# Activation transposes moved from TensorE through PSUM to DMA transposes on the sync queue, with a two-slot staging buffer

A Trainium2 kernel in raw Bass for eight cores, reviewed for correctness before it was run.

## The reference

~~~python
import jax, jax.numpy as jnp
from jax import lax
import numpy as np
D_MODEL = 1024
BATCH = 8
SEQ = 2048
DEPTH = 1
DEC_BATCH = 128
DEC_SEQ = 8
PAST_LEN = 16384
PAGE_SIZE = 128
MIX_WIDTH = D_MODEL
CONV_DIM = MIX_WIDTH // 2
CONV_GROUPS = 8
CONV_K = 3
HEADS_B = 8
HEAD_DIM_B = (MIX_WIDTH - CONV_DIM) // HEADS_B
CHUNK_DIM = HEADS_B * HEAD_DIM_B
CHUNK = 128
D_FF = ((8 * D_MODEL // 3 + 127) // 128) * 128
PLE_DIM = 256
IN_COLS = 3 * CONV_DIM + 2 * CHUNK_DIM
EPS = 1e-6
kernel_name = "hymba_conv_gmlp_macaron_step"
def rmsnorm(x, g):
    xf = x.astype(jnp.float32)
    y = xf * lax.rsqrt(jnp.mean(xf * xf, axis=-1, keepdims=True) + EPS)
    return (y * g.astype(jnp.float32)).astype(x.dtype)
def swiglu(x, w_gate, w_up, w_down):
    return (jax.nn.silu(x @ w_gate) * (x @ w_up)) @ w_down
def causal_dwconv(prev, z, w):
    L = z.shape[1]
    full = jnp.concatenate([prev, z], axis=1)
    y = sum(w[k] * full[:, k:k + L] for k in range(CONV_K))
    return y, full[:, full.shape[1] - (CONV_K - 1):]
def chunk_spatial_mix(v, w_s, b_s):
    B, L, H, D = v.shape
    n_chunks = -(-L // CHUNK)
    pad = n_chunks * CHUNK - L
    vp = jnp.pad(v, ((0, 0), (0, pad), (0, 0), (0, 0))).reshape(B, n_chunks, CHUNK, H, D)
    causal = jnp.tril(jnp.ones((CHUNK, CHUNK), dtype=bool))
    wm = jnp.where(causal[None], w_s, jnp.zeros_like(w_s))
    out = jnp.einsum('hts,bcshd->bcthd', wm, vp) + b_s.T[None, None, :, :, None]
    return out.reshape(B, n_chunks * CHUNK, H, D)[:, :L]
def layer(x, p_emb, conv_prev,
          ffn1_pre_g, ffn1_post_g, ffn1_w_gate, ffn1_w_up, ffn1_w_down,
          mix_pre_g, mix_post_g, w_in, conv_w, v_norm_g, w_s, b_s, out_g_a, out_g_b, w_out,
          ffn2_pre_g, ffn2_post_g, ffn2_w_gate, ffn2_w_up, ffn2_w_down,
          ple_w_gate, ple_w_proj, ple_post_g):
    B, L, _ = x.shape
    h = x + 0.5 * rmsnorm(swiglu(rmsnorm(x, ffn1_pre_g), ffn1_w_gate, ffn1_w_up, ffn1_w_down), ffn1_post_g)
    n = rmsnorm(h, mix_pre_g)
    proj = n @ w_in
    o = 0
    b_a = proj[..., o:o + CONV_DIM]; o += CONV_DIM
    c_a = proj[..., o:o + CONV_DIM]; o += CONV_DIM
    h_a = proj[..., o:o + CONV_DIM]; o += CONV_DIM
    u = proj[..., o:o + CHUNK_DIM]; o += CHUNK_DIM
    v = proj[..., o:o + CHUNK_DIM]
    conv_out, new_conv = causal_dwconv(conv_prev, c_a * h_a, conv_w)
    y_a = b_a * conv_out
    v_n = rmsnorm(v.reshape(B, L, HEADS_B, HEAD_DIM_B), v_norm_g)
    mixed = chunk_spatial_mix(v_n, w_s, b_s)
    y_b = (u.reshape(B, L, HEADS_B, HEAD_DIM_B) * mixed).reshape(B, L, CHUNK_DIM)
    n_cur = ((L - 1) % CHUNK) + 1
    v_cur = v_n[:, L - n_cur:]
    y = jnp.concatenate([rmsnorm(y_a, out_g_a), rmsnorm(y_b, out_g_b)], axis=-1) @ w_out
    h = h + rmsnorm(y, mix_post_g)
    h = h + 0.5 * rmsnorm(swiglu(rmsnorm(h, ffn2_pre_g), ffn2_w_gate, ffn2_w_up, ffn2_w_down), ffn2_post_g)
    gate = jax.nn.sigmoid(h @ ple_w_gate)
    h = h + rmsnorm(gate * (p_emb @ ple_w_proj), ple_post_g)
    return h, new_conv, v_cur
def setup_inputs(seed: int = 0) -> dict:
    key = jax.random.key(seed)
    ks = iter(jax.random.split(key, 40))
    f32 = jnp.float32
    def nrm(shape, scale):
        return jax.random.normal(next(ks), shape, f32) * scale
    def gain(shape):
        return 1.0 + 0.05 * jax.random.normal(next(ks), shape, f32)
    d = {}
    d["x_prompt"] = nrm((BATCH, SEQ, D_MODEL), 1.0)
    d["x_sample"] = nrm((DEC_BATCH, DEC_SEQ, D_MODEL), 1.0)
    d["p_prompt"] = nrm((DEPTH, BATCH, SEQ, PLE_DIM), 1.0)
    d["p_sample"] = nrm((DEPTH, DEC_BATCH, DEC_SEQ, PLE_DIM), 1.0)
    d["state_conv"] = nrm((DEPTH, DEC_BATCH, CONV_K - 1, CONV_DIM), 1.0)
    d["ffn1_pre_g"] = gain((DEPTH, D_MODEL))
    d["ffn1_post_g"] = gain((DEPTH, D_MODEL))
    d["ffn1_w_gate"] = nrm((DEPTH, D_MODEL, D_FF), D_MODEL ** -0.5)
    d["ffn1_w_up"] = nrm((DEPTH, D_MODEL, D_FF), D_MODEL ** -0.5)
    d["ffn1_w_down"] = nrm((DEPTH, D_FF, D_MODEL), D_FF ** -0.5)
    d["mix_pre_g"] = gain((DEPTH, D_MODEL))
    d["mix_post_g"] = gain((DEPTH, D_MODEL))
    d["w_in"] = nrm((DEPTH, D_MODEL, IN_COLS), D_MODEL ** -0.5)
    d["conv_w"] = nrm((DEPTH, CONV_K, CONV_DIM), CONV_K ** -0.5)
    d["v_norm_g"] = gain((DEPTH, HEADS_B, HEAD_DIM_B))
    d["w_s"] = nrm((DEPTH, HEADS_B, CHUNK, CHUNK), CHUNK ** -0.5)
    d["b_s"] = 1.0 + nrm((DEPTH, HEADS_B, CHUNK), 0.1)
    d["out_g_a"] = gain((DEPTH, CONV_DIM))
    d["out_g_b"] = gain((DEPTH, CHUNK_DIM))
    d["w_out"] = nrm((DEPTH, MIX_WIDTH, D_MODEL), MIX_WIDTH ** -0.5)
    d["ffn2_pre_g"] = gain((DEPTH, D_MODEL))
    d["ffn2_post_g"] = gain((DEPTH, D_MODEL))
    d["ffn2_w_gate"] = nrm((DEPTH, D_MODEL, D_FF), D_MODEL ** -0.5)
    d["ffn2_w_up"] = nrm((DEPTH, D_MODEL, D_FF), D_MODEL ** -0.5)
    d["ffn2_w_down"] = nrm((DEPTH, D_FF, D_MODEL), D_FF ** -0.5)
    d["ple_w_gate"] = nrm((DEPTH, D_MODEL, D_MODEL), D_MODEL ** -0.5)
    d["ple_w_proj"] = nrm((DEPTH, PLE_DIM, D_MODEL), PLE_DIM ** -0.5)
    d["ple_post_g"] = gain((DEPTH, D_MODEL))
    return d
def reference(x_prompt, x_sample, p_prompt, p_sample, state_conv,
              ffn1_pre_g, ffn1_post_g, ffn1_w_gate, ffn1_w_up, ffn1_w_down,
              mix_pre_g, mix_post_g, w_in, conv_w, v_norm_g, w_s, b_s, out_g_a, out_g_b, w_out,
              ffn2_pre_g, ffn2_post_g, ffn2_w_gate, ffn2_w_up, ffn2_w_down,
              ple_w_gate, ple_w_proj, ple_post_g):
    hp, hs = x_prompt, x_sample
    conv_p_list, conv_s_list, vp_list, vs_list = [], [], [], []
    for i in range(DEPTH):
        w = (ffn1_pre_g[i], ffn1_post_g[i], ffn1_w_gate[i], ffn1_w_up[i], ffn1_w_down[i],
             mix_pre_g[i], mix_post_g[i], w_in[i], conv_w[i], v_norm_g[i], w_s[i], b_s[i],
             out_g_a[i], out_g_b[i], w_out[i],
             ffn2_pre_g[i], ffn2_post_g[i], ffn2_w_gate[i], ffn2_w_up[i], ffn2_w_down[i],
             ple_w_gate[i], ple_w_proj[i], ple_post_g[i])
        zeros_prev = jnp.zeros((hp.shape[0], CONV_K - 1, CONV_DIM), hp.dtype)
        hp, conv_p, v_p = layer(hp, p_prompt[i], zeros_prev, *w)
        hs, conv_s, v_s = layer(hs, p_sample[i], state_conv[i].astype(hs.dtype), *w)
        conv_p_list.append(conv_p)
        conv_s_list.append(conv_s)
        vp_list.append(v_p)
        vs_list.append(v_s)
    new_conv_prompt = jnp.stack(conv_p_list)
    new_conv_sample = jnp.stack(conv_s_list)
    chunk_v_prompt = jnp.stack(vp_list)
    chunk_v_sample = jnp.stack(vs_list)
    return (hp, hs, new_conv_prompt, new_conv_sample, chunk_v_prompt, chunk_v_sample)
~~~

## The kernel before

This version passed the check below.

~~~python
import numpy as np
import concourse.bass as bass
import concourse.mybir as mybir
from concourse.bass_utils import run_bass_kernel_spmd
F32 = mybir.dt.float32
BF16 = mybir.dt.bfloat16
AF = mybir.ActivationFunctionType
ALU = mybir.AluOpType
AX = mybir.AxisListType
NCORES = 8
D = 1024
FF = 2816
NFF = 22
SEQ = 2048
NSAMP = 128
NTOK = SEQ + NSAMP
WMAX = 1152
PLE = 256
EPS = 1e-6
NSLOT = 8
SLOT_EL = 4096
NFILL = 44
BIGF = 13824
G1PRE, G1POST, GMPRE, GMPOST, G2PRE, G2POST, GPLE = range(7)
NGAIN = 7
CW, CGV, CGA, CGB = 0, 12, 16, 20
NGC = 24
_COLLECT = None
_USED = None
class Ev:
    __slots__ = ("sem", "val", "key", "idx")
    def __init__(self, sem, val, key, idx=None):
        self.sem, self.val, self.key, self.idx = sem, val, key, idx
def _flat(evs, out):
    for e in evs:
        if e is None:
            continue
        if isinstance(e, (list, tuple)):
            _flat(e, out)
        else:
            out.append(e)
    return out
class Eng:
    def __init__(self, nc, e, name):
        self.e, self.name = e, name
        self.sem = nc.alloc_semaphore("sem_" + name)
        self.n = 0
        self.idx = 0
        self.seen = {}
    def wait(self, *evs):
        best = {}
        for ev in _flat(evs, []):
            if ev.key not in best or best[ev.key].val < ev.val:
                best[ev.key] = ev
        for ev in best.values():
            if self.seen.get(ev.key, 0) >= ev.val:
                continue
            self.e.wait_ge(ev.sem, ev.val)
            self.seen[ev.key] = ev.val
            if _COLLECT is not None and ev.idx is not None:
                _COLLECT.add((ev.key, ev.idx))
    def mark(self, ins):
        self.idx += 1
        if _USED is not None and (self.name, self.idx) not in _USED:
            return Ev(self.sem, self.n, self.name, self.idx)
        self.n += 1
        ins.then_inc(self.sem, 1)
        return Ev(self.sem, self.n, self.name, self.idx)
class DmaSem:
    def __init__(self, nc, name):
        self.sem = nc.alloc_semaphore(name)
        self.name = name
        self.n = 0
    def add(self, ins):
        self.n += 16
        ins.then_inc(self.sem, 16)
        return Ev(self.sem, self.n, self.name)
class Bank:
    def __init__(self, ap):
        self.t = ap
        self.free = []
class Pass:
    def __init__(self, idx, rows, tiles, sample):
        self.idx, self.rows, self.tiles, self.sample = idx, rows, tiles, sample
        self.nb = len(rows)
    def blocks(self, ti):
        c0, w = self.tiles[ti]
        return list(range(c0 // 128, (c0 + w) // 128))
PASSES = [
    Pass(0, [128 * b for b in range(8)] + [SEQ], [(0, 384), (384, 384), (768, 384)], 8),
    Pass(1, [1024 + 128 * b for b in range(8)], [(0, 512), (512, 512)], None),
]
def build_program():
    nc = bass.Bass("TRN2", target_bir_lowering=False)
    def din(name, shape):
        return nc.dram_tensor(name, list(shape), F32, kind="ExternalInput").ap()
    def dout(name, shape):
        return nc.dram_tensor(name, list(shape), F32, kind="ExternalOutput").ap()
    x_d = din("x", [NTOK, D])
    pT_d = din("pT", [128, 2, NTOK])
    sc_d = din("sc", [128, 4, 32])
    gain_d = din("gain", [NGAIN, D])
    gcol_d = din("gcol", [128, NGC])
    gv_d = din("gv", [1, 512])
    w_d = din("w", [NFILL, 128, SLOT_EL])
    wsT_d = din("wsT", [128, 8, 128])
    wsS_d = din("wsS", [128, 8, 8])
    bs_d = din("bs", [2, 4, 128])
    y_d = dout("y", [NTOK, D])
    ncp_d = dout("ncp", [128, 8])
    ncs_d = dout("ncs", [128, 128])
    cvp_d = dout("cvp", [128, 512])
    cvs_d = dout("cvs", [128, 512])
    SP = Eng(nc, nc.sync, "sp")
    PE = Eng(nc, nc.tensor, "pe")
    ACT = Eng(nc, nc.scalar, "act")
    DVE = Eng(nc, nc.vector, "dve")
    POOL = Eng(nc, nc.gpsimd, "pool")
    h_t = nc.alloc_sbuf_tensor("h", [128, 9, D], F32)
    nT_t = nc.alloc_sbuf_tensor("nT", [128, 8, WMAX], BF16)
    big_t = nc.alloc_sbuf_tensor("big", [128, 2 * BIGF], BF16)
    ring_t = nc.alloc_sbuf_tensor("ring", [128, NSLOT, SLOT_EL], BF16)
    gain_t = nc.alloc_sbuf_tensor("gains", [128, 3, D], F32)
    zsc_t = nc.alloc_sbuf_tensor("zsc", [128, 2, D], F32)
    sg_t = nc.alloc_sbuf_tensor("sg", [128, 2, 512], F32)
    ident_t = nc.alloc_sbuf_tensor("ident", [128, 128], BF16)
    ones_t = nc.alloc_sbuf_tensor("ones", [128, 128], BF16)
    wmT_t = nc.alloc_sbuf_tensor("wmT", [128, 8, 128], BF16)
    wmTs_t = nc.alloc_sbuf_tensor("wmTs", [128, 8, 128], BF16)
    bbc_t = nc.alloc_sbuf_tensor("bbc", [128, 4, 128], F32)
    gc_t = nc.alloc_sbuf_tensor("gc", [128, NGC], F32)
    st_t = nc.alloc_sbuf_tensor("st", [128, 16, 4], F32)
    sv_t = nc.alloc_sbuf_tensor("sv", [128, 4, 3, 8], F32)
    carry_t = nc.alloc_sbuf_tensor("carry", [128, 4, 2], F32)
    sct_t = nc.alloc_sbuf_tensor("sct", [128, 4, 32], F32)
    ncv_t = nc.alloc_sbuf_tensor("ncv", [128, 4, 32], F32)
    bigf = big_t[:].bitcast(F32)
    hmid = big_t[:, 0:NFF * WMAX].rearrange("p (j s) -> p j s", j=NFF)
    ZR, YAB, MIXO = 0, 4608, 9216
    pT_v = bigf[:, 12672:12672 + 1152].bitcast(BF16).rearrange("p (k s) -> p k s", k=2)
    def nb(b, j0):
        return hmid[:, j0:j0 + 8, b * 128:(b + 1) * 128]
    def nbx(i):
        o = 8192 + 512 * (i % 8)
        return bigf[:, o:o + 512].bitcast(BF16).rearrange("p (k s) -> p k s", k=8)
    def gb(b):
        return zsc_t[:, 0, :] if b == 8 else bigf[:, 1024 * b:1024 * (b + 1)]
    ps = [nc.alloc_psum_tensor("ps%d" % i, [128, 1024], F32) for i in range(4)]
    banks = [Bank(ps[i // 2][:, 512 * (i % 2):512 * (i % 2) + 512]) for i in range(8)]
    rot = {"all": 0, "pair": 0, "tp": 0}
    def get_bank():
        b = banks[rot["all"] % 8]
        rot["all"] += 1
        assert b.free is not None
        PE.wait(b.free)
        b.free = None
        return b
    def get_tp():
        b = banks[6 + rot["tp"] % 2]
        rot["tp"] += 1
        assert b.free is not None
        PE.wait(b.free)
        b.free = None
        return b
    def get_pair():
        i = rot["pair"] % 3
        rot["pair"] += 1
        lo, hi = banks[2 * i], banks[2 * i + 1]
        assert lo.free is not None and hi.free is not None
        PE.wait(lo.free, hi.free)
        lo.free = hi.free = None
        return ps[i], lo, hi
    def mm_group(out_ap, pairs, wait=None):
        PE.wait(wait)
        n = len(pairs)
        ins = None
        for i, (l, r) in enumerate(pairs):
            ins = nc.tensor.matmul(out_ap, l, r, start=(i == 0), stop=(i == n - 1))
        return PE.mark(ins)
    def act(wait, **kw):
        ACT.wait(wait)
        return ACT.mark(nc.scalar.activation(**kw))
    def stt(wait, out, in0, scalar, in1, op0=ALU.mult, op1=ALU.mult):
        DVE.wait(wait)
        return DVE.mark(nc.vector.scalar_tensor_tensor(out=out, in0=in0, scalar=scalar, in1=in1, op0=op0, op1=op1))
    def tt(wait, out, in0, in1, op):
        DVE.wait(wait)
        return DVE.mark(nc.vector.tensor_tensor(out=out, in0=in0, in1=in1, op=op))
    def copy_v(wait, out, in_):
        DVE.wait(wait)
        return DVE.mark(nc.vector.tensor_copy(out, in_))
    slot_sem = [DmaSem(nc, "slot%d" % i) for i in range(NSLOT)]
    slot_rel = [None] * NSLOT
    fill_ev = {}
    wr = {"issued": 0, "used": 0}
    MAXFLY = 3
    FULL, HALF = SLOT_EL, SLOT_EL // 2
    FILL_W = [FULL] * 16 + [HALF] + [FULL] * 5 + [FULL] * 2 + [FULL] * 16 + [HALF] + [FULL] * 2 + [HALF]
    assert len(FILL_W) == NFILL
    def issue_next():
        f = wr["issued"]
        if f >= 2 * NFILL:
            return
        s = f % NSLOT
        POOL.wait(slot_rel[s], fill_ev.get(f - MAXFLY))
        ev = None
        for o in range(0, FILL_W[f % NFILL], HALF):
            ev = slot_sem[s].add(nc.gpsimd.dma_start(out=ring_t[:, s, o:o + HALF], in_=w_d[f % NFILL, :, o:o + HALF]))
        fill_ev[f] = ev
        wr["issued"] += 1
    def release(f, ev):
        slot_rel[f % NSLOT] = ev
        issue_next()
    def next_fill():
        f = wr["used"]
        wr["used"] += 1
        return f, fill_ev[f]
    def slot(f, kw, n):
        return ring_t[:, f % NSLOT, 0:kw * n].rearrange("p (k n) -> p k n", k=kw)
    gain_sem = [DmaSem(nc, "gain%d" % i) for i in range(3)]
    gain_ev = {}
    def gain_load(i, wait=None):
        if i >= 2 * NGAIN:
            return
        SP.wait(wait)
        gain_ev[i] = gain_sem[i % 3].add(nc.sync.dma_start(
            out=gain_t[:, i % 3, :], in_=gain_d[i % NGAIN:i % NGAIN + 1, :].broadcast_to([128, D])))
    def gain(i):
        return gain_t[:, i % 3, :]
    st_n = {"i": 0}
    def rstd_of(src, junk, wait, n, c=1.0):
        e = st_n["i"] % 16
        st_n["i"] += 1
        s = st_t[:, e, :]
        e1 = act(wait, out=junk, in_=src, func=AF.Square, accum_out=s[:, 0:1])
        e2 = act([e1], out=s[:, 1:2], in_=s[:, 0:1], func=AF.Ln, bias=c * EPS, scale=c / n)
        e3 = act([e2], out=s[:, 2:3], in_=s[:, 1:2], func=AF.Exp, scale=-0.5)
        return s[:, 2:3], e3
    tq = []
    nT_ev = {}
    def queue_T(b, src, wait):
        tq.append((b, src, wait))
    def emit_T(bank_of, on_act=True):
        b, src, wait = tq.pop(0)
        bank = bank_of()
        o = bank.t.bitcast(BF16).rearrange("p (k s) -> p k s", k=8)
        PE.wait(wait, ev_ident)
        ins = None
        for k in range(8):
            ins = nc.tensor.transpose(o[:, k, :], src[:, k, :], ident_t[:])
        ev = PE.mark(ins)
        dst = nT_t[:, :, b * 128:(b + 1) * 128]
        if on_act:
            e = act([ev], out=dst, in_=o, func=AF.Copy)
        else:
            e = copy_v([ev], dst, o)
        bank.free = e
        nT_ev[b] = e
        return ev
    h_ev = {}
    def pre(b, gi, dst, junk_wait=None):
        r, e3 = rstd_of(h_t[:, b, :], dst, [h_ev[b], junk_wait], D)
        e = stt([e3, gain_ev[gi]], dst, h_t[:, b, :].rearrange("p (k s) -> p k s", k=8), r,
                gain(gi).rearrange("p (k s) -> p k s", k=8))
        return e
    pc = {"ev": None}
    def pchain(ins):
        pc["ev"] = POOL.mark(ins)
        POOL.wait(pc["ev"])
        return pc["ev"]
    identf = bigf[:, 5952:6080]
    mask_v = bigf[:, 5696:5824]
    mbd_v = bigf[:, 5824:5952]
    pchain(nc.gpsimd.memset(identf, 0.0))
    ev_if = pchain(nc.gpsimd.affine_select(out=identf, in_=identf, compare_op=ALU.not_equal, fill=1.0, base=0,
                                           pattern=[[-1, 128]], channel_multiplier=1))
    for _ in range(3):
        issue_next()
    h_sem = [DmaSem(nc, "h%d" % b) for b in range(9)]
    def x_load(P, b, wait=None):
        SP.wait(wait)
        h_ev[b] = h_sem[b].add(nc.sync.dma_start(out=h_t[:, b, :], in_=x_d[P.rows[b]:P.rows[b] + 128, :]))
    x_load(PASSES[0], 0)
    gain_load(0)
    for b in range(1, 9):
        x_load(PASSES[0], b)
    c_sem = DmaSem(nc, "consts")
    wst_v = bigf[:, 4608:5632].rearrange("p (h s) -> p h s", h=8)
    wss_v = bigf[:, 5632:5696].rearrange("p (h s) -> p h s", h=8)
    c_sem.add(nc.sync.dma_start(out=gc_t[:], in_=gcol_d))
    c_sem.add(nc.sync.dma_start(out=wst_v, in_=wsT_d))
    c_sem.add(nc.sync.dma_start(out=wss_v, in_=wsS_d))
    c_sem.add(nc.sync.dma_start(out=sct_t[:], in_=sc_d))
    for hf in range(2):
        ev_c = c_sem.add(nc.sync.dma_start(out=bbc_t[64 * hf:64 * hf + 64, :, :],
                                           in_=bs_d[hf:hf + 1, :, :].broadcast_to([64, 4, 128])))
    gain_load(1)
    gain_load(2)
    ev_ident = copy_v([ev_if], ident_t[:], identf)
    pchain(nc.gpsimd.memset(ones_t[:], 1.0 / 512.0))
    pchain(nc.gpsimd.memset(mask_v, 1.0))
    pchain(nc.gpsimd.affine_select(out=mask_v, in_=mask_v, compare_op=ALU.is_ge, fill=0.0, base=0,
                                   pattern=[[1, 128]], channel_multiplier=-1))
    mbd3 = mbd_v.rearrange("p (q s) -> p q s", q=16)
    pchain(nc.gpsimd.memset(mbd_v, 1.0))
    pchain(nc.gpsimd.affine_select(out=mbd3, in_=mbd3, compare_op=ALU.is_ge, fill=0.0, base=0,
                                   pattern=[[-8, 16], [0, 8]], channel_multiplier=1))
    pchain(nc.gpsimd.affine_select(out=mbd3, in_=mbd3, compare_op=ALU.is_ge, fill=0.0, base=7,
                                   pattern=[[8, 16], [0, 8]], channel_multiplier=-1))
    pchain(nc.gpsimd.affine_select(out=mbd_v, in_=mbd_v, compare_op=ALU.is_ge, fill=0.0, base=0,
                                   pattern=[[1, 128]], channel_multiplier=-1))
    ev_pc = pchain(nc.gpsimd.memset(carry_t[:], 0.0))
    while wr["issued"] < NSLOT:
        issue_next()
    const = {}
    def late_consts():
        const["wm"] = tt([ev_pc, ev_c], wmT_t[:], wst_v, mask_v.unsqueeze(1).broadcast_to([128, 8, 128]), ALU.mult)
        const["wms"] = tt([ev_pc, ev_c], wmTs_t[:].rearrange("p h (q t) -> p h q t", q=16),
                          wss_v.unsqueeze(2).broadcast_to([128, 8, 16, 8]),
                          mbd3.unsqueeze(1).broadcast_to([128, 8, 16, 8]), ALU.mult)
    def gcol(i):
        return gc_t[:, i:i + 1]
    sg_free = [None, None]
    sgc = {"i": 0}
    hm = {"ev": None}
    def gu_unit(P, f, fev, j0, ti, guard):
        c0, w = P.tiles[ti]
        cols = slice(c0, c0 + w)
        sv = ring_t[:, f % NSLOT, :]
        wg = sv[:, 0:2048].rearrange("p (k n) -> p k n", k=8)
        wu = sv[:, 2048:4096].rearrange("p (k n) -> p k n", k=8)
        evl = None
        for jj in range(2):
            j = j0 + jj
            js = slice(jj * 128, (jj + 1) * 128)
            bg = get_bank()
            evg = mm_group(bg.t[:, 0:w], [(wg[:, k, js], nT_t[:, k, cols]) for k in range(8)],
                           wait=[fev, [nT_ev[b] for b in P.blocks(ti)]])
            bu = get_bank()
            evl = mm_group(bu.t[:, 0:w], [(wu[:, k, js], nT_t[:, k, cols]) for k in range(8)])
            si = sgc["i"] % 2
            sgc["i"] += 1
            ev_s = act([evg, sg_free[si]], out=sg_t[:, si, 0:w], in_=bg.t[:, 0:w], func=AF.Silu)
            bg.free = ev_s
            hm["ev"] = tt([ev_s, evl, guard(j)], hmid[:, j, cols], bu.t[:, 0:w], sg_t[:, si, 0:w], ALU.mult)
            bu.free = hm["ev"]
            sg_free[si] = hm["ev"]
        return evl
    def gu_stage(P, heads, guard, after_first=None):
        hd = [next_fill() for _ in range(heads)]
        evl = None
        nt = len(P.tiles)
        for ti in range(nt):
            while any(b not in nT_ev for b in P.blocks(ti)):
                emit_T(get_bank)
            for s, (f, fev) in enumerate(hd):
                if s == heads - 1 and ti + 1 < nt:
                    while tq and tq[0][0] in P.blocks(ti + 1):
                        emit_T(get_bank)
                evl = gu_unit(P, f, fev, 2 * s, ti, guard)
                if ti == 0 and s == 0 and after_first is not None:
                    after_first()
                if ti == nt - 1:
                    release(f, evl)
        assert not tq
        for s in range(heads, NFF // 2):
            f, fev = next_fill()
            for ti in range(nt):
                evl = gu_unit(P, f, fev, 2 * s, ti, guard)
            release(f, evl)
    zfree = [None, None]
    def post_stat(b, pair, ev, c, j0):
        pt, lo, hi = pair
        return rstd_of(pt[:].rearrange("p (k s) -> p k s", k=8), nb(b, j0), [ev], D, c)
    def post_apply(b, pair, st, gi):
        pt, lo, hi = pair
        zi = b % 2
        r, e3 = st
        e = stt([e3, gain_ev[gi], zfree[zi]], zsc_t[:, zi, :], pt[:], r, gain(gi))
        lo.free = hi.free = e
        h_ev[b] = zfree[zi] = tt([e], h_t[:, b, :], h_t[:, b, :], zsc_t[:, zi, :], ALU.add)
        return e
    def proj_block(P, b, nk, lhs, per, fl, wait, release_as_used):
        pair = get_pair()
        pt, lo, hi = pair
        PE.wait(wait)
        ins = None
        if release_as_used:
            for k in range(nk):
                f, fev = fl[k // per]
                PE.wait(fev)
                sv = slot(f, per, 1024) if (k // per) * per + per <= nk else slot(f, nk - (k // per) * per, 1024)
                for o, half in ((lo, 0), (hi, 1)):
                    ins = nc.tensor.matmul(o.t, lhs(k), sv[:, k % per, half * 512:half * 512 + 512],
                                           start=(k == 0), stop=(k == nk - 1))
                if k % per == per - 1 or k == nk - 1:
                    ev = PE.mark(ins)
                    release(f, ev)
            return pair, ev
        for o, half in ((lo, 0), (hi, 1)):
            for k in range(nk):
                f, fev = fl[k // per]
                PE.wait(fev)
                sv = ring_t[:, f % NSLOT, (k % per) * 1024 + half * 512:(k % per) * 1024 + half * 512 + 512]
                ins = nc.tensor.matmul(o.t, lhs(k), sv, start=(k == 0), stop=(k == nk - 1))
        return pair, PE.mark(ins)
    def tok_stage(P, nk, nfl, lhs, wait, gpost, c, lag, j0, pre_fn, hooks=None):
        fl = [next_fill() for _ in range(nfl)]
        pend = None
        for b in range(P.nb):
            last = b == P.nb - 1
            pair, ev = proj_block(P, b, nk, lambda k, b=b: lhs(b, k), 4, fl, wait(b), last)
            if hooks and b in hooks:
                hooks[b]()
            st = post_stat(b, pair, ev, c, j0)
            while tq and tq[0][0] <= b - lag:
                emit_T(get_tp)
            e = post_apply(b, pair, st, gpost)
            if lag == 1:
                pre_fn(b, ev)
            else:
                if pend is not None:
                    pre_fn(*pend)
                pend = (b, ev)
        if pend is not None:
            pre_fn(*pend)
        return e
    vo_sem = DmaSem(nc, "vo")
    gv_sem = DmaSem(nc, "gv")
    o_sem = DmaSem(nc, "small")
    cnt = {"sq": 0, "v": 0, "vn": 0}
    carry = {"ev": ev_pc}
    def mixer(P):
        nt = len(P.tiles)
        wm = max(w for _, w in P.tiles)
        zt = [bigf[:, ZR + i * 4 * (wm + 2):ZR + (i + 1) * 4 * (wm + 2)].rearrange("p (c s) -> p c s", c=4)
              for i in range(2)]
        zs = bigf[:, ZR + 3088:ZR + 3728].rearrange("p (c q s) -> p c q s", c=4, q=16)
        yab = bigf[:, YAB:YAB + 4 * WMAX].rearrange("p (c s) -> p c s", c=4)
        mixo = bigf[:, MIXO:MIXO + 4 * WMAX].rearrange("p (c s) -> p c s", c=4)
        vn = [bigf[:, ZR + 256 * i:ZR + 256 * (i + 1)].bitcast(BF16) for i in range(8)]
        sq = [bigf[:, ZR + 2048 + 256 * i:ZR + 2304 + 256 * i].bitcast(BF16) for i in range(4)]
        gvb = bigf[:, ZR + 3072:ZR + 3584]
        vout = bigf[:, ZR + 3584:ZR + 4096]
        sqv = [sg_t[:, i, :] for i in range(2)]
        fC, evC = next_fill()
        fH, evH = next_fill()
        def proj(f, fev, ti, c):
            c0, w = P.tiles[ti]
            b = get_bank()
            sv = slot(f, 8, 512)
            ev = mm_group(b.t[:, 0:w], [(sv[:, k, c * 128:(c + 1) * 128], nT_t[:, k, c0:c0 + w]) for k in range(8)],
                          wait=[fev, [nT_ev[x] for x in P.blocks(ti)]])
            return b, ev
        def parts(ti):
            c0, w = P.tiles[ti]
            smp = P.sample is not None and P.sample in P.blocks(ti)
            return c0, w, (w - 128 if smp else w), smp
        conv_ev = {}
        ev_zi = None
        e_carry = carry["ev"]
        evl = None
        for ti in range(nt):
            c0, w, wp, smp = parts(ti)
            z = zt[ti % 2]
            if ti == 0:
                ev_zi = copy_v([e_carry, ev_pc], z[:, :, 0:2], carry_t[:])
            if smp:
                ev_zs = copy_v([ev_c], zs[:, :, :, 0:2], sct_t[:].rearrange("p c (q s) -> p c q s", q=16))
            ca = []
            for c in range(4):
                b, evl = proj(fC, evC, ti, c)
                e = act([evl, conv_ev.get(ti - 2)], out=z[:, c, 2:2 + wp], in_=b.t[:, 0:wp], func=AF.Copy)
                if smp:
                    e = act(None, out=zs[:, c, :, 2:10], in_=b.t[:, wp:w].rearrange("p (q s) -> p q s", q=16),
                            func=AF.Copy)
                b.free = e
                ca.append(e)
            if ti == nt - 1:
                release(fC, evl)
            zev = []
            for c in range(4):
                b, evl = proj(fH, evH, ti, c)
                e = tt([evl, ca[c]], z[:, c, 2:2 + wp], b.t[:, 0:wp], z[:, c, 2:2 + wp], ALU.mult)
                if smp:
                    zv = zs[:, c, :, 2:10]
                    e = tt(None, zv, b.t[:, wp:w].rearrange("p (q s) -> p q s", q=16), zv, ALU.mult)
                b.free = e
                zev.append(e)
            if ti == nt - 1:
                release(fH, evl)
            if ti == 0:
                while tq:
                    ev_T = emit_T(get_bank)
            if ti + 1 < nt:
                ev_zi2 = copy_v([zev[3], conv_ev.get(ti - 1)], zt[(ti + 1) % 2][:, :, 0:2], z[:, :, wp:wp + 2])
            else:
                e_carry = copy_v([zev[3]], carry_t[:], z[:, :, wp:wp + 2])
            ce = []
            for c in range(4):
                e = act([zev[c], ev_zi, ev_T], out=yab[:, c, c0:c0 + wp], in_=z[:, c, 2:2 + wp], func=AF.Copy,
                        scale=gcol(CW + 8 + c))
                if smp:
                    e = act(None, out=yab[:, c, c0 + wp:c0 + w].rearrange("p (q s) -> p q s", q=16),
                            in_=zs[:, c, :, 2:10], func=AF.Copy, scale=gcol(CW + 8 + c))
                ce.append(e)
            for sh, kk in ((1, 1), (2, 0)):
                for c in range(4):
                    o = yab[:, c, c0:c0 + wp]
                    e = stt([ce[c], ev_zi], o, z[:, c, 2 - sh:2 - sh + wp], gcol(CW + kk * 4 + c), o,
                            ALU.mult, ALU.add)
                    if smp:
                        o = yab[:, c, c0 + wp:c0 + w].rearrange("p (q s) -> p q s", q=16)
                        e = stt([ev_zs], o, zs[:, c, :, 2 - sh:10 - sh], gcol(CW + kk * 4 + c), o, ALU.mult, ALU.add)
                    ce[c] = e
            conv_ev[ti] = ce
            if smp:
                e_ncv = copy_v([zev], ncv_t[:].rearrange("p c (q s) -> p c q s", q=16), zs[:, :, :, 8:10])
                SP.wait(e_ncv)
                o_sem.add(nc.sync.dma_start(out=ncs_d, in_=ncv_t[:].rearrange("p c s -> p (c s)")))
            if ti + 1 < nt:
                ev_zi = ev_zi2
        carry["ev"] = e_carry
        conv_all = [conv_ev[nt - 1], e_carry]
        if P.sample is not None:
            conv_all.append(e_ncv)
        if P.idx == 1:
            SP.wait(e_carry)
            o_sem.add(nc.sync.dma_start(out=ncp_d, in_=carry_t[:].rearrange("p c s -> p (c s)")))
        SP.wait(conv_all)
        ev_gv = gv_sem.add(nc.sync.dma_start(out=gvb, in_=gv_d.broadcast_to([128, 512])))
        fV, evV = next_fill()
        fB, evB = next_fill()
        fU, evU = next_fill()
        sq_free = [conv_all] * 4
        sqv_free = [None, None]
        vn_free = [None] * 8
        rs_free = zfree
        out_blk = P.sample if P.sample is not None else 7
        vo_ev = {"ev": None}
        y_ev = {}
        stat_pend = []
        norm_ev = {}
        def square(src, w, ev):
            i = cnt["sq"] % 4
            cnt["sq"] += 1
            e = act([ev, sq_free[i]], out=sq[i][:, 0:w], in_=src, func=AF.Square)
            return i, e
        def stat(sqs, w, bank_of=get_bank):
            bank = bank_of()
            for c, (i, e) in enumerate(sqs):
                PE.wait(e)
                ins = nc.tensor.matmul(bank.t[:, 0:w], ones_t[:], sq[i][:, 0:w], start=(c == 0), stop=(c == 3))
                sq_free[i] = PE.mark(ins)
            return bank, sq_free[i]
        def rstd_bc(bank, ev, dst, w, wait):
            e1 = act([ev, wait], out=dst[:, 0:w], in_=bank.t[:, 0:w], func=AF.Ln, bias=EPS, scale=1.0)
            bank.free = e1
            return act([e1], out=dst[:, 0:w], in_=dst[:, 0:w], func=AF.Exp, scale=-0.5)
        def vblock(b, vslots, prev):
            bank = get_bank()
            sv = slot(fV, 8, 512)
            ev = mm_group(bank.t, [(nT_t[:, k, b * 128:(b + 1) * 128], sv[:, k, :]) for k in range(8)],
                          wait=[evV, nT_ev[b]])
            i = cnt["v"] % 4
            qi = cnt["v"] % 2
            cnt["v"] += 1
            s = sv_t[:, i, :, :]
            e1 = act([ev, sqv_free[qi]], out=sqv[qi], in_=bank.t, func=AF.Square)
            DVE.wait(e1)
            e2 = DVE.mark(nc.vector.tensor_reduce(out=s[:, 0, :], in_=sqv[qi].rearrange("p (h d) -> p h d", h=8),
                                                  axis=AX.X, op=ALU.add))
            sqv_free[qi] = e2
            e3 = act([e2], out=s[:, 1, :], in_=s[:, 0, :], func=AF.Ln, bias=EPS, scale=1.0 / 64.0)
            e4 = act([e3], out=s[:, 2, :], in_=s[:, 1, :], func=AF.Exp, scale=-0.5)
            return b, bank, s, e4, ev
        def vfinish(b, bank, s, e4, ev):
            k = cnt["vn"] % 8
            cnt["vn"] += 1
            rb = s[:, 2, :].unsqueeze(2).broadcast_to([128, 8, 64])
            src = bank.t.rearrange("p (h d) -> p h d", h=8)
            e = tt([e4, vn_free[k], conv_all], vn[k].rearrange("p (h d) -> p h d", h=8), src, rb, ALU.mult)
            if b == out_blk:
                e5 = tt(None, vout.rearrange("p (h d) -> p h d", h=8), src, rb, ALU.mult)
                bank.free = e5
                e6 = tt([e5, ev_gv], vout, vout, gvb, ALU.mult)
                SP.wait(e6)
                vo_ev["ev"] = vo_sem.add(nc.sync.dma_start(out=cvs_d if P.sample is not None else cvp_d, in_=vout))
            else:
                bank.free = e
            return k, e
        def norm_tile(ti, bank_of=get_bank):
            c0, w = P.tiles[ti]
            par = ti % 2
            ra, rb = zsc_t[:, par, 0:512], zsc_t[:, par, 512:1024]
            ya, yb, ev_u = y_ev[ti]
            e_b = rstd_bc(*stat(yb, w, bank_of), rb, w, rs_free[par])
            e = None
            for c in range(8):
                src = yab[:, c, c0:c0 + w] if c < 4 else mixo[:, c - 4, c0:c0 + w]
                e = stt([ya if c < 4 else e_b, ev_u], nT_t[:, c, c0:c0 + w], src, gcol(CGA + c if c < 4 else CGB + c - 4),
                        (ra if c < 4 else rb)[:, 0:w])
            rs_free[par] = e
            for b in P.blocks(ti):
                norm_ev[b] = e
        for ti in range(nt):
            c0, w, wp, smp = parts(ti)
            blks = P.blocks(ti)
            vs = []
            prev = None
            for b in blks:
                cur = vblock(b, vs, prev)
                if prev is not None:
                    vs.append(vfinish(*prev))
                prev = cur
            vs.append(vfinish(*prev))
            if ti == nt - 1:
                release(fV, prev[4])
            if ti >= 1:
                norm_tile(ti - 1)
            sqa = []
            for c in range(4):
                b, evl = proj(fB, evB, ti, c)
                y = yab[:, c, c0:c0 + w]
                e = tt([evl], y, b.t[:, 0:w], y, ALU.mult)
                b.free = e
                sqa.append(square(y, w, e))
            if ti == nt - 1:
                release(fB, evl)
            for c in range(4):
                bank = get_bank()
                ins = None
                for i, b in enumerate(blks):
                    k, e = vs[i]
                    PE.wait(e, const["wms"] if b == P.sample else const["wm"])
                    wmx = wmTs_t if b == P.sample else wmT_t
                    for half in range(2):
                        hh = 2 * c + half
                        ins = nc.tensor.matmul(bank.t[64 * half:64 * half + 64, i * 128:(i + 1) * 128],
                                               vn[k][:, hh * 64:(hh + 1) * 64], wmx[:, hh, :], start=True, stop=True)
                evm = PE.mark(ins)
                npb = wp // 128
                e = stt([evm, ev_c], mixo[:, c, c0:c0 + wp].rearrange("p (n s) -> p n s", n=npb),
                        bank.t[:, 0:wp].rearrange("p (n s) -> p n s", n=npb), gcol(CGV + c),
                        bbc_t[:, c, :].unsqueeze(1).broadcast_to([128, npb, 128]), ALU.mult, ALU.add)
                if smp:
                    e = stt(None, mixo[:, c, c0 + wp:c0 + w].rearrange("p (q s) -> p q s", q=16),
                            bank.t[:, wp:w].rearrange("p (q s) -> p q s", q=16), gcol(CGV + c),
                            bbc_t[:, c, 0:8].unsqueeze(1).broadcast_to([128, 16, 8]), ALU.mult, ALU.add)
                bank.free = e
                mix_e = e
            for k, _ in vs:
                vn_free[k] = evm
            e_a = rstd_bc(*stat(sqa, w), zsc_t[:, ti % 2, 0:512], w, rs_free[ti % 2])
            sqb = []
            for c in range(4):
                b, evl = proj(fU, evU, ti, c)
                y = mixo[:, c, c0:c0 + w]
                e = tt([evl, mix_e], y, b.t[:, 0:w], y, ALU.mult)
                b.free = e
                sqb.append(square(y, w, e))
            y_ev[ti] = (e_a, sqb, evl)
        release(fU, evl)
        def tail():
            norm_tile(nt - 1, get_tp)
        return norm_ev, tail, vo_ev["ev"]
    pt_sem = DmaSem(nc, "pT")
    y_sem = [DmaSem(nc, "y%d" % b) for b in range(9)]
    out_ev = {}
    def ple(P, N, base, pT_ev, groups):
        fg = [next_fill() for _ in range(2)]
        fp, evp = next_fill()
        nxt = {"x": [], "stt": None}
        def xchain(blks):
            for b in blks:
                if N is not None and b < N.nb:
                    e = pre(b, base + NGAIN, nbx(b))
                    queue_T(b, nbx(b), e)
        prevg = []
        for gi, grp in enumerate(groups):
            lastg = gi == len(groups) - 1
            sig = {}
            for b in grp:
                while tq and b not in nT_ev:
                    emit_T(get_tp)
                pair, ev = proj_block(P, b, 8, lambda k, b=b: nT_t[:, k, b * 128:(b + 1) * 128], 4, fg, [nT_ev[b]],
                                      lastg and b == grp[-1])
                pt, lo, hi = pair
                e = act([ev, gb_guard(b)], out=gb(b), in_=pt[:], func=AF.Sigmoid)
                lo.free = hi.free = e
                sig[b] = e
                if gi == 0 and b == grp[-1]:
                    while tq:
                        emit_T(get_tp)
                del nT_ev[b]
            if N is not None:
                while tq:
                    emit_T(get_tp, on_act=False)
            zev = {}
            for b in grp:
                pair = get_pair()
                pt, lo, hi = pair
                PE.wait(evp, pT_ev)
                ins = None
                for o, half in ((lo, 0), (hi, 1)):
                    for k in range(2):
                        sv = ring_t[:, fp % NSLOT, k * 1024 + half * 512:k * 1024 + half * 512 + 512]
                        ins = nc.tensor.matmul(o.t, pT_v[:, k, b * 128:(b + 1) * 128], sv, start=(k == 0), stop=(k == 1))
                ev = PE.mark(ins)
                zev[b] = tt([ev, sig[b]], gb(b), pt[:], gb(b), ALU.mult)
                lo.free = hi.free = zev[b]
                if lastg and b == grp[-1]:
                    release(fp, ev)
            xchain(prevg)
            st = {}
            for b in grp:
                st[b] = rstd_of(gb(b), sg_t[:].rearrange("p a s -> p (a s)"), [zev[b]], D)
            for b in grp:
                r, e3 = st[b]
                e = stt([e3, gain_ev[base + GPLE]], gb(b), gb(b), r, gain(base + GPLE))
                nxt["stt"] = e
                e = tt([e], gb(b), gb(b), h_t[:, b, :], ALU.add)
                SP.wait(e)
                out_ev[b] = y_sem[b].add(nc.sync.dma_start(out=y_d[P.rows[b]:P.rows[b] + 128, :], in_=gb(b)))
                if N is not None and b < N.nb:
                    x_load(N, b, [e])
            prevg = grp
        gain_load(base + GPLE + 3, [nxt["stt"]])
        xchain(prevg)
    guards = {"gb8": None}
    def gb_guard(b):
        return guards["gb8"] if b == 8 else None
    x_T = {}
    def first_norms(blks):
        for b in blks:
            e = pre(b, 0, nbx(b), x_T.get(b - 8))
            queue_T(b, nbx(b), e)
    first_norms(range(3))
    for b in range(3):
        x_T[b] = emit_T(get_bank, on_act=False)
    first_norms(range(3, 6))
    def rest_of_start():
        first_norms(range(6, 9))
        late_consts()
    for P in PASSES:
        base = P.idx * NGAIN
        N = PASSES[P.idx + 1] if P.idx == 0 else None
        def guard1(j, P=P):
            if P.idx == 0:
                return None
            lo, hi = j * 576 // 1024, (j * 576 + 575) // 1024
            return [out_ev.get(x) for x in range(lo, hi + 1) if x < 8]
        def guard_none(j):
            return None
        gu_stage(P, 2 if P.idx == 0 else 4, guard1, rest_of_start if P.idx == 0 else None)
        hm1 = hm["ev"]
        gain_load(base + GMPOST, [hm1])
        def pre_mid(gi, j0):
            def f(b, ev_d):
                e = pre(b, gi, nb(b, j0), ev_d)
                queue_T(b, nb(b, j0), e)
                last_pre["ev"] = e
            return f
        last_pre = {"ev": None}
        nT_ev.clear()
        tok_stage(P, NFF, 6, lambda b, k: hmid[:, k, b * 128:(b + 1) * 128], lambda b: [hm["ev"]],
                  base + G1POST, 4.0, 1, 14, pre_mid(base + GMPRE, 14))
        gain_load(base + G2PRE, [last_pre["ev"]])
        gain_load(base + G2POST, [last_pre["ev"]])
        norm_ev, tail, vo_last = mixer(P)
        ACT.wait(vo_last)
        nT_ev.clear()
        tok_stage(P, 8, 2, lambda b, k: nT_t[:, k, b * 128:(b + 1) * 128], lambda b: [norm_ev[b]],
                  base + GMPOST, 1.0, 3, 0, pre_mid(base + G2PRE, 0), {0: tail})
        gain_load(base + GPLE, [last_pre["ev"]])
        gain_load(base + NGAIN, [last_pre["ev"]])
        POOL.wait(vo_last, last_pre["ev"])
        w = P.tiles[-1][0] + P.tiles[-1][1]
        pT_ev = None
        for i, r0 in enumerate(sorted(set([P.rows[0]] + ([P.rows[8]] if P.nb == 9 else [])))):
            n = 1024 if i == 0 else 128
            pT_ev = pt_sem.add(nc.gpsimd.dma_start(out=pT_v[:, :, i * 1024:i * 1024 + n], in_=pT_d[:, :, r0:r0 + n]))
        gu_stage(P, 3, guard_none, None)
        def cast(b, ev_d):
            e = copy_v([h_ev[b], ev_d], nb(b, 14), h_t[:, b, :].rearrange("p (k s) -> p k s", k=8))
            queue_T(b, nb(b, 14), e)
        nT_ev.clear()
        tok_stage(P, NFF, 6, lambda b, k: hmid[:, k, b * 128:(b + 1) * 128], lambda b: [hm["ev"]],
                  base + G2POST, 4.0, 1, 14, cast)
        gain_load(base + NGAIN + 1, [h_ev[P.nb - 1]])
        guards["gb8"] = h_ev[P.nb - 1]
        groups = [[0, 1, 2], [3, 4, 5], [6, 7, 8]] if P.nb == 9 else [[0, 1, 2], [3, 4, 5], [6], [7]]
        ple(P, N, base, pT_ev, groups)
        if P.nb == 9:
            zfree[0] = out_ev[8]
    for ds in [o_sem, vo_sem] + y_sem:
        SP.wait(Ev(ds.sem, ds.n, ds.name))
    assert wr["used"] == 2 * NFILL and wr["issued"] == 2 * NFILL
    return nc
def build_two_pass():
    global _COLLECT, _USED
    _COLLECT, _USED = set(), None
    build_program()
    _USED, _COLLECT = _COLLECT, None
    try:
        return build_program()
    finally:
        _USED = None
_CACHE = {}
def kernel(**inputs):
    f32 = np.float32
    g = lambda k: np.asarray(inputs[k], dtype=f32)
    xp, xsm = g("x_prompt"), g("x_sample")
    pp, psm = g("p_prompt")[0], g("p_sample")[0]
    scv = g("state_conv")[0]
    def cols(v, n):
        return v.reshape(n, 128).T
    gcol = np.concatenate([cols(g("conv_w")[0], 12), cols(g("v_norm_g")[0], 4), cols(g("out_g_a")[0], 4),
                           cols(g("out_g_b")[0], 4)], axis=1)
    gain = np.stack([g("ffn1_pre_g")[0], g("ffn1_post_g")[0], g("mix_pre_g")[0], g("mix_post_g")[0],
                     g("ffn2_pre_g")[0], g("ffn2_post_g")[0], g("ple_post_g")[0]])
    W = np.zeros((NFILL, 128, SLOT_EL), f32)
    def kp(w):
        return w.reshape(w.shape[0] // 128, 128, w.shape[1]).transpose(1, 0, 2)
    def put(f, a):
        W[f, :, 0:a.shape[1] * a.shape[2]] = a.reshape(128, -1)
    def put_gu(f, wg, wu):
        a, b = kp(wg), kp(wu)
        for s in range(11):
            W[f + s, :, 0:2048] = a[:, :, s * 256:(s + 1) * 256].reshape(128, 2048)
            W[f + s, :, 2048:4096] = b[:, :, s * 256:(s + 1) * 256].reshape(128, 2048)
    def put_k4(f, w):
        a = kp(w)
        for s in range(0, a.shape[1], 4):
            put(f + s // 4, a[:, s:s + 4, :])
    put_gu(0, g("ffn1_w_gate")[0], g("ffn1_w_up")[0])
    put_k4(11, g("ffn1_w_down")[0])
    win = kp(g("w_in")[0])
    for i, blk in enumerate([1, 2, 4, 0, 3]):
        put(17 + i, win[:, :, blk * 512:(blk + 1) * 512])
    put_k4(22, g("w_out")[0])
    put_gu(24, g("ffn2_w_gate")[0], g("ffn2_w_up")[0])
    put_k4(35, g("ffn2_w_down")[0])
    put_k4(41, g("ple_w_gate")[0])
    put(43, kp(g("ple_w_proj")[0]))
    ws = g("w_s")[0]
    shared = {
        "gain": gain, "gcol": gcol, "gv": g("v_norm_g")[0].reshape(1, 512), "w": W,
        "wsT": ws.transpose(2, 0, 1),
        "wsS": np.tile(ws[:, 0:8, 0:8].transpose(2, 0, 1), (16, 1, 1)),
        "bs": g("b_s")[0].reshape(4, 2, 128).transpose(1, 0, 2),
    }
    shared = {k: np.ascontiguousarray(v, dtype=f32) for k, v in shared.items()}
    in_maps = []
    for c in range(NCORES):
        m = dict(shared)
        m["x"] = np.ascontiguousarray(np.concatenate([xp[c], xsm[16 * c:16 * c + 16].reshape(128, D)], axis=0))
        p = np.concatenate([pp[c], psm[16 * c:16 * c + 16].reshape(128, PLE)], axis=0)
        m["pT"] = np.ascontiguousarray(p.T.reshape(2, 128, NTOK).transpose(1, 0, 2))
        s = scv[16 * c:16 * c + 16].reshape(16, 2, 4, 128)
        m["sc"] = np.ascontiguousarray(s.transpose(3, 2, 0, 1).reshape(128, 4, 32))
        in_maps.append(m)
    if "nc" not in _CACHE:
        _CACHE["nc"] = build_two_pass()
    res = run_bass_kernel_spmd(_CACHE["nc"], in_maps, core_ids=list(range(NCORES)))
    R = res.results
    y_prompt = np.stack([np.asarray(R[c]["y"])[:SEQ] for c in range(NCORES)]).astype(f32)
    y_sample = np.concatenate([np.asarray(R[c]["y"])[SEQ:].reshape(16, 8, D) for c in range(NCORES)]).astype(f32)
    ncp = np.stack([np.asarray(R[c]["ncp"]).reshape(128, 4, 2).transpose(2, 1, 0).reshape(2, 512)
                    for c in range(NCORES)])[None].astype(f32)
    ncs = np.concatenate([np.asarray(R[c]["ncs"]).reshape(128, 4, 16, 2).transpose(2, 3, 1, 0).reshape(16, 2, 512)
                          for c in range(NCORES)])[None].astype(f32)
    cvp = np.stack([np.asarray(R[c]["cvp"]).reshape(128, 8, 64) for c in range(NCORES)])[None].astype(f32)
    cvs = np.concatenate([np.asarray(R[c]["cvs"]).reshape(16, 8, 8, 64) for c in range(NCORES)])[None].astype(f32)
    return (y_prompt, y_sample, ncp, ncs, cvp, cvs)
~~~

## The change

The 128x1024 bf16 activation blocks used to be transposed by eight TensorE transposes into a PSUM bank and copied to `nT_t` by ScalarE or VectorE. This version issues one SBUF-to-SBUF DMA transpose per block from the sync queue, which frees TensorE time, PSUM banks and evacuation copies. The mid-layer norms and the final cast now write their normalised block into a small rotating buffer `nbr_t`, whose reuse is guarded by the event of the transpose that read it. `ncv_t` shares the storage of `sct_t` so that the new buffer fits in SBUF.

~~~diff
--- before.py
+++ after.py
@@ -132,15 +132,22 @@
     st_t = nc.alloc_sbuf_tensor("st", [128, 16, 4], F32)
     sv_t = nc.alloc_sbuf_tensor("sv", [128, 4, 3, 8], F32)
     carry_t = nc.alloc_sbuf_tensor("carry", [128, 4, 2], F32)
     sct_t = nc.alloc_sbuf_tensor("sct", [128, 4, 32], F32)
-    ncv_t = nc.alloc_sbuf_tensor("ncv", [128, 4, 32], F32)
+    ncv_t = sct_t
     bigf = big_t[:].bitcast(F32)
     hmid = big_t[:, 0:NFF * WMAX].rearrange("p (j s) -> p j s", j=NFF)
     ZR, YAB, MIXO = 0, 4608, 9216
     pT_v = bigf[:, 12672:12672 + 1152].bitcast(BF16).rearrange("p (k s) -> p k s", k=2)
     def nb(b, j0):
         return hmid[:, j0:j0 + 8, b * 128:(b + 1) * 128]
+    nbr_t = nc.alloc_sbuf_tensor("nbr", [128, 2, 8, 128], BF16)
+    nbr_ev = [None, None]
+    nbr_n = {"i": 0}
+    def nbr():
+        i = nbr_n["i"] % 2
+        nbr_n["i"] += 1
+        return i, nbr_t[:, i, :, :]
     def nbx(i):
         o = 8192 + 512 * (i % 8)
         return bigf[:, o:o + 512].bitcast(BF16).rearrange("p (k s) -> p k s", k=8)
     def gb(b):
@@ -237,27 +244,20 @@
         e3 = act([e2], out=s[:, 2:3], in_=s[:, 1:2], func=AF.Exp, scale=-0.5)
         return s[:, 2:3], e3
     tq = []
     nT_ev = {}
-    def queue_T(b, src, wait):
-        tq.append((b, src, wait))
+    def queue_T(b, src, wait, ri=None):
+        tq.append((b, src, wait, ri))
+    t_sem = [DmaSem(nc, "t%d" % b) for b in range(9)]
     def emit_T(bank_of, on_act=True):
-        b, src, wait = tq.pop(0)
-        bank = bank_of()
-        o = bank.t.bitcast(BF16).rearrange("p (k s) -> p k s", k=8)
-        PE.wait(wait, ev_ident)
-        ins = None
-        for k in range(8):
-            ins = nc.tensor.transpose(o[:, k, :], src[:, k, :], ident_t[:])
-        ev = PE.mark(ins)
-        dst = nT_t[:, :, b * 128:(b + 1) * 128]
-        if on_act:
-            e = act([ev], out=dst, in_=o, func=AF.Copy)
-        else:
-            e = copy_v([ev], dst, o)
-        bank.free = e
+        b, src, wait, ri = tq.pop(0)
+        SP.wait(wait)
+        e = t_sem[b].add(nc.sync.dma_start(out=nT_t[:, :, b * 128:(b + 1) * 128],
+                                           in_=src, transpose=True))
         nT_ev[b] = e
-        return ev
+        if ri is not None:
+            nbr_ev[ri] = e
+        return e
     h_ev = {}
     def pre(b, gi, dst, junk_wait=None):
         r, e3 = rstd_of(h_t[:, b, :], dst, [h_ev[b], junk_wait], D)
         e = stt([e3, gain_ev[gi]], dst, h_t[:, b, :].rearrange("p (k s) -> p k s", k=8), r,
@@ -514,9 +514,9 @@
                         e = stt([ev_zs], o, zs[:, c, :, 2 - sh:10 - sh], gcol(CW + kk * 4 + c), o, ALU.mult, ALU.add)
                     ce[c] = e
             conv_ev[ti] = ce
             if smp:
-                e_ncv = copy_v([zev], ncv_t[:].rearrange("p c (q s) -> p c q s", q=16), zs[:, :, :, 8:10])
+                e_ncv = copy_v([zev, ev_zs], ncv_t[:].rearrange("p c (q s) -> p c q s", q=16), zs[:, :, :, 8:10])
                 SP.wait(e_ncv)
                 o_sem.add(nc.sync.dma_start(out=ncs_d, in_=ncv_t[:].rearrange("p c s -> p (c s)")))
             if ti + 1 < nt:
                 ev_zi = ev_zi2
@@ -756,10 +756,11 @@
         hm1 = hm["ev"]
         gain_load(base + GMPOST, [hm1])
         def pre_mid(gi, j0):
             def f(b, ev_d):
-                e = pre(b, gi, nb(b, j0), ev_d)
-                queue_T(b, nb(b, j0), e)
+                ri, dst = nbr()
+                e = pre(b, gi, dst, [ev_d, nbr_ev[ri]])
+                queue_T(b, dst, e, ri)
                 last_pre["ev"] = e
             return f
         last_pre = {"ev": None}
         nT_ev.clear()
@@ -781,10 +782,11 @@
             n = 1024 if i == 0 else 128
             pT_ev = pt_sem.add(nc.gpsimd.dma_start(out=pT_v[:, :, i * 1024:i * 1024 + n], in_=pT_d[:, :, r0:r0 + n]))
         gu_stage(P, 3, guard_none, None)
         def cast(b, ev_d):
-            e = copy_v([h_ev[b], ev_d], nb(b, 14), h_t[:, b, :].rearrange("p (k s) -> p k s", k=8))
-            queue_T(b, nb(b, 14), e)
+            ri, dst = nbr()
+            e = copy_v([h_ev[b], ev_d, nbr_ev[ri]], dst, h_t[:, b, :].rearrange("p (k s) -> p k s", k=8))
+            queue_T(b, dst, e, ri)
         nT_ev.clear()
         tok_stage(P, NFF, 6, lambda b, k: hmid[:, k, b * 128:(b + 1) * 128], lambda b: [hm["ev"]],
                   base + G2POST, 4.0, 1, 14, cast)
         gain_load(base + NGAIN + 1, [h_ev[P.nb - 1]])
~~~

## The check

The check is the build for the chip, then a run in the instruction-level simulator with its race detector on. The run must end, and the outputs must be finite and agree with the reference within bounds. The ways it can end:

A. it passes
B. a data race: two accesses to the same memory (SBUF, PSUM or DRAM) that nothing orders, a PSUM bank conflict among them
C. a semaphore race: a wait that different increments can meet, or an increment or clear that is not ordered with a wait and can change what the wait sees
D. deadlock or hang: instructions wait on each other for ever, whether the build finds the cycle, the simulator stops, or the run times out
E. NaN or inf turns up in an output or on the way
F. wrong values: finite, but they differ from the reference by more than the check allows
G. a read of memory that was never written or still holds another tile's data, or an access out of bounds
H. the build refuses the kernel: no space, an operand or instruction that the hardware rules do not allow, or a check of the builder such as low-precision accumulation
I. the chip stops the program with an error

## The review, before the run

**SBUF space.** The earlier tensors sum to 209,152 bytes per partition. Dropping `ncv` (512) and adding `nbr` (4,096) gives 212,736. The Trainium skill's SBUF page leaves about 208 KiB usable, so very little remains. It is tight but appears to fit.

**DMA transpose legality.** The data is bf16, 128 partitions, issued from SP, with an SBUF destination. Offsets are multiples of 256 bytes, and `nbr` starts at 208,640, a multiple of 32. These meet the constraints on the DMA skill page. Only one queue transposes, so there is no second crossbar stream. The code needs `out[p,k,s] = in[s,k,p]` on a 3-D pattern. No line shown proves that the builder takes this form, so some build risk remains.

**`t_sem[b]`.** There is one semaphore per block, +16 per transpose and four transposes per pass. PE waits for each value before the next source for that block can exist, so increments cannot mix.

**`nT_t` overwrite.** A transpose for block b waits for `pre` or `cast` of b. That follows the projection of b through ScalarE and VectorE, so PE has finished reading those columns. Safe.

**`nbx` sources.** Block 8 reuses slot 0 behind `x_T.get(b - 8)`, now the DMA event. `hmid` rows j>=14 overlap `nbx`, but PE has waited for every `nT_ev` in the head units before reaching them. Safe.

**`ncv_t = sct_t`.** The copy waits on `[zev, ev_zs]`, so `sct` has been read first. Only pass 0 uses it. Safe.

**Deadlock.** Every SP wait names an event emitted earlier in program order. Safe.

**`nbr_t`, the least trusted place.** There are two slots taken in turn. The guard `nbr_ev[ri]` is set only inside `emit_T`, when the transpose is issued. A block still sitting in `tq` is therefore not protected. The question is how many blocks can be queued when `nbr()` is called.

- Lag 1 (`G1POST` and `cast`): block b-1 is emitted before block b is written. At most one is queued, so two slots suffice.
- Lag 3 (`GMPOST`), inside the loop: iteration b emits up to b-3, leaving `[b-2]`. It then calls `pre_fn(b-1)`, leaving `[b-2, b-1]`. The reused slot belonged to b-3, which has just been emitted. Safe.
- Lag 3, after the loop: `if pend is not None: pre_fn(*pend)` runs for block nb-1 with no emission before it. `tq` still holds `[nb-3, nb-2]`. The new call takes the slot of nb-3.

In pass 0 (nb=9), iteration 8 emits block 5, and `pre_fn(7)` leaves `[6, 7]`. Then `pre_fn(8)` takes block 6's slot. Its guard is the event of block 4's transpose, already complete, so ScalarE's junk square and VectorE's result overwrite block 6's unread data. The transpose of block 6 is issued later, in `gu_stage(P, 3, ...)`. In pass 1 (nb=8), block 7 overwrites block 5 in the same way.

The old code wrote `nb(b, 0)`, a separate place per block, so three queued entries were harmless.

**Does this show as a race?** The transpose of block 6 waits on its own, older VectorE event. Before it, however, SP executes `gain_load(base + GPLE, [last_pre["ev"]])`, and `last_pre` is block 8's `pre`. SP is in order, so the overwrite has finished before the transpose starts. ScalarE's junk write follows block 6's VectorE write through `h_ev[8]`. All accesses are ordered, and the transpose reads the wrong block every time.

**Effect.** The second FFN of block 6 runs on block 8's normalised rows, and in pass 1 block 5 runs on block 7's. That is 256 of 2,176 tokens per core with a wrong FFN2 term of about 0.5 rms, carried on into the gate and `y`. Everything stays finite, but the error is far beyond bf16 rounding. `ncp`, `ncs`, `cvp` and `cvs` are computed earlier and are unaffected.

Chances: A 3%, B 6%, C 1%, D 2%, E 1%, F 73%, G 1%, H 12%, I 1%.

Forecast: F.

## The result

The version gave wrong values.

~~~text
output 0 (8, 2048, 1024): relative error 1.407e-01 (under 2e-2 is asked for); farthest at (1, 893, 921): 4.274859428405762 for -0.06136906147003174
output 1 (128, 8, 1024): relative error 3.722e-03 (under 2e-2 is asked for); farthest at (61, 3, 981): 2.4555959701538086 for 2.498380184173584
output 2 (1, 8, 2, 512): relative error 4.222e-03 (under 2e-2 is asked for); farthest at (0, 3, 1, 426): 5.59123420715332 for 5.561430931091309
output 3 (1, 128, 2, 512): relative error 4.235e-03 (under 2e-2 is asked for); farthest at (0, 113, 1, 485): -3.5662901401519775 for -3.6044921875
output 4 (1, 8, 128, 8, 64): relative error 3.008e-03 (under 2e-2 is asked for); farthest at (0, 7, 12, 7, 33): -0.007876545190811157 for 0.009808916598558426
output 5 (1, 128, 8, 8, 64): relative error 3.015e-03 (under 2e-2 is asked for); farthest at (0, 60, 2, 4, 14): -0.24023349583148956 for -0.22132402658462524
~~~

## Why

**The fault.** The staging buffer `nbr_t` has two slots, taken in turn by `i = nbr_n["i"] % 2`. A writer's guard against reusing a slot too early is its wait for `nbr_ev[ri]`. That entry is set in `emit_T`, by `nbr_ev[ri] = e`, when the transpose is issued. A block that is still waiting in `tq` has no transpose event yet, so nothing keeps its slot. Two slots suffice only while at most one earlier block is queued at the moment `nbr()` is called.

The `GMPOST` stage calls `tok_stage` with lag 3 and breaks this once per pass.

- Inside the loop, trip b first runs `while tq and tq[0][0] <= b - lag:` and then `pre_fn(*pend)` for block b-1. At that call only b-2 is queued, which is safe.
- After the loop, `pre_fn(*pend)` runs for block nb-1 with no `emit_T` before it. `tq` then holds nb-3 and nb-2, and the new block takes the slot of nb-3.

**Pass 0, counted.** The `G1POST` stage takes staging numbers 0 to 8, and `GMPOST` takes 9 to 17. Block 6 has number 15 and block 8 has number 17, so both are in slot 1. Trip 8 issues the transpose of block 5 and leaves 6 in `tq`. `pre_fn` for block 7 makes it 6, 7. The call after the loop then stages block 8 in slot 1. Its guard is the event of block 4 (number 13), the last transpose issued from that slot. Block 6's rows are overwritten before its transpose has been issued.

**Pass 1, counted.** `GMPOST` takes numbers 35 to 42. Block 5 has number 40 and block 7 has number 42, both in slot 0. Block 5 is overwritten by block 7.

**Why wrong values and not a race.** The late transposes are issued in `gu_stage(P, 3, guard_none, None)`. Before that, SP has run `gain_load(base + GPLE, [last_pre["ev"]])`, whose wait is on the last block's `pre`. Every access is ordered, and the transpose reads the newer block each time.

**The message.** Row 893 of output 0 lies in rows 768 to 895, which are block 6 of pass 0. Damaged rows in output 0 are 128 per pass, 256 of 2048 in all. A rough estimate takes terms of variance 1, 0.25, 1, 0.25 and 1 in the output. A wrong, uncorrelated FFN2 term gives an error variance of 0.5, and the changed gate adds about 0.05. The local error is then about 0.4, and 0.4 times the square root of 256/2048 is about 0.14. If the check uses a norm ratio, this agrees with 1.407e-01.

The other outputs fit as well. Output 1 is block 8 of pass 0, the overwriter, whose own data are right. Outputs 2 to 5 come from the mixer, before the `GMPOST` stage of their pass.

**Repair.** None is shown. A small one is to pass lag 2 instead of 3 in the `GMPOST` call. Block nb-3 is then transposed in the last trip, and at the final `pre_fn` only nb-2 is queued. The guard then waits for the transpose that really read the slot. This is a cure in the ordering, not run. A third slot would also cover the queue depth, but it costs 2,048 bytes where very little of the usable space of about 208 KiB is left.

The sharing `ncv_t = sct_t` with its added `ev_zs` wait, the per-block `t_sem`, and the DMA transpose itself have nothing to do with the failure. Outputs 1 to 5 all pass through DMA transposes and agree with the reference.

**Not settled.** Only one bad element of output 0 is printed, so the damage to block 5 of pass 1 rests on the count and on the size of the error.

## On a chip

Yes: the same ordered overwrite would happen on a chip, so block 6 of pass 0 and block 5 of pass 1 would get another block's second FFN input, with finite results and no error reported. This rests on the code's waits and program order; no run on a chip is shown.

## The review in hindsight

The review was right in both cause and letter. The deciding step was to count `tq` at the one `nbr()` call outside the loop: "`if pend is not None: pre_fn(*pend)` runs for block nb-1 with no emission before it." It noticed that the guard is set at issue, so a queued block is not protected, and it did not stop at the steady state of the loop, which is safe.

The second good step was to ask whether this shows as a race. It found the SP wait on `last_pre["ev"]` ahead of the late transposes and chose F over B. The farthest element, row 893, falls in the block it named. The doubt it left open, the 3-D form of the DMA transpose, was closed by the run: the build took it, and outputs 1 to 5 agree.

## What to carry to other kernels

When a separate location per block is replaced by a small rotating buffer, count how many entries can be written but not yet consumed at every call that takes a slot, including the drain code after the loop. A reuse guard recorded when the consumer is issued does not protect an entry whose consumer is still waiting in a software queue. Such a fault can be fully ordered, so that no race is reported and the comparison with the reference is what shows it in a run.
